# Start-up reordering: normalisation constants loaded from the sync queue under their own semaphore, and the mixer-constant preparation on the vector engine moved into the prologue

A Trainium2 kernel in raw Bass, reviewed for correctness before it was run.

## The reference

~~~python
import jax, jax.numpy as jnp
from jax import lax
import numpy as np
D_MODEL = 2048
BATCH = 1
SEQ = 256
DEPTH = 2
MIX_WIDTH = D_MODEL
EPS = 1e-6
LRU_WIDTH = MIX_WIDTH // 2
LRU_BLOCKS = 8
LRU_BLOCK_W = LRU_WIDTH // LRU_BLOCKS
CONV_W = 4
LRU_C = 8.0
MLSTM_WIDTH = MIX_WIDTH // 2
MLSTM_HEADS = 4
MLSTM_DV = MLSTM_WIDTH // MLSTM_HEADS
MLSTM_DK = MLSTM_DV // 2
MLSTM_QK = MLSTM_HEADS * MLSTM_DK
MLSTM_CHUNK = 128
AB_IN = 2 * LRU_WIDTH + 2 * MLSTM_QK + 2 * MLSTM_WIDTH + 2 * MLSTM_HEADS
SB_HEADS = 16
SB_HEAD_DIM = MIX_WIDTH // SB_HEADS
SB_BLOCK = 128
FFN_HIDDEN = ((8 * D_MODEL // 3 + 255) // 256) * 256
kernel_name = "hybrid_rglru_mlstm_stickbreaking_adaln"
def rmsnorm(x, g):
    xf = x.astype(jnp.float32)
    y = xf * lax.rsqrt(jnp.mean(xf * xf, axis=-1, keepdims=True) + EPS)
    return (y * g.astype(jnp.float32)).astype(x.dtype)
def causal_depthwise_conv(x, w, b):
    C = x.shape[-1]
    y = lax.conv_general_dilated(x, w[:, None, :], window_strides=(1,), padding=[(CONV_W - 1, 0)],
                                 dimension_numbers=("NWC", "WIO", "NWC"), feature_group_count=C)
    return y + b
def _linear_recurrence_combine(e1, e2):
    a1, b1 = e1
    a2, b2 = e2
    return a1 * a2, a2 * b1 + b2
def rglru(x, gate_w, gate_b, lam):
    B, S, _ = x.shape
    xb = x.reshape(B, S, LRU_BLOCKS, LRU_BLOCK_W)
    g = jnp.einsum("bsnd,gnde->gbsne", xb, gate_w).reshape(2, B, S, LRU_WIDTH) + gate_b[:, None, None, :]
    r = jax.nn.sigmoid(g[0])
    i = jax.nn.sigmoid(g[1])
    log_a = LRU_C * r * jax.nn.log_sigmoid(lam)
    a = jnp.exp(log_a)
    u = jnp.sqrt(-jnp.expm1(2.0 * log_a)) * (i * x)
    _, h = lax.associative_scan(_linear_recurrence_combine, (a, u), axis=1)
    return h
def mlstm_chunkwise(q, k, v, ig, fg):
    B, S, H, _ = q.shape
    L = MLSTM_CHUNK
    NC = S // L
    def chunks(t):
        t = t.reshape((B, NC, L, H) + t.shape[3:])
        return jnp.moveaxis(jnp.moveaxis(t, 1, 0), 3, 2)
    qc = chunks(q)
    kc = chunks(k * (MLSTM_DK ** -0.5))
    vc = chunks(v)
    lic = chunks(ig)
    lfc = chunks(jax.nn.log_sigmoid(fg))
    causal = jnp.tril(jnp.ones((L, L), dtype=bool))
    def step(carry, xs):
        C, n, m = carry
        qb, kb, vb, li, lf = xs
        bcum = jnp.cumsum(lf, axis=-1)
        Dm = jnp.where(causal, bcum[..., :, None] - bcum[..., None, :] + li[..., None, :], -jnp.inf)
        m_inter = bcum + m[..., None]
        m_t = jnp.maximum(m_inter, jnp.max(Dm, axis=-1))
        w_intra = jnp.exp(Dm - m_t[..., None])
        w_inter = jnp.exp(m_inter - m_t)
        s = jnp.einsum("bhtd,bhsd->bhts", qb, kb) * w_intra
        num = jnp.einsum("bhts,bhsv->bhtv", s, vb) + w_inter[..., None] * jnp.einsum("bhvd,bhtd->bhtv", C, qb)
        den = jnp.sum(s, axis=-1) + w_inter * jnp.einsum("bhd,bhtd->bht", n, qb)
        h = num / jnp.maximum(jnp.abs(den), jnp.exp(-m_t))[..., None]
        b_last = bcum[..., -1]
        gk = b_last[..., None] - bcum + li
        m_new = jnp.maximum(b_last + m, jnp.max(gk, axis=-1))
        decay = jnp.exp(b_last + m - m_new)
        wk = jnp.exp(gk - m_new[..., None])
        C_new = decay[..., None, None] * C + jnp.einsum("bhs,bhsv,bhsd->bhvd", wk, vb, kb)
        n_new = decay[..., None] * n + jnp.einsum("bhs,bhsd->bhd", wk, kb)
        return (C_new, n_new, m_new), h
    init = (jnp.zeros((B, H, MLSTM_DV, MLSTM_DK), jnp.float32),
            jnp.zeros((B, H, MLSTM_DK), jnp.float32),
            jnp.zeros((B, H), jnp.float32))
    _, hs = lax.scan(step, init, (qc, kc, vc, lic, lfc))
    return jnp.transpose(hs, (1, 0, 3, 2, 4)).reshape(B, S, H, MLSTM_DV)
def rglru_mlstm_mixer(h, w_in, w_out, conv_w, conv_b, gate_w, gate_b, lam, m_gate_b, m_norm_g):
    B, S, _ = h.shape
    f32 = jnp.float32
    proj = (h @ w_in).astype(f32)
    cuts = np.cumsum([LRU_WIDTH, LRU_WIDTH, MLSTM_QK, MLSTM_QK, MLSTM_WIDTH, MLSTM_WIDTH, MLSTM_HEADS])
    xa, ya, q, k, v, o, ig, fg = jnp.split(proj, cuts, axis=-1)
    xa = causal_depthwise_conv(xa, conv_w.astype(f32), conv_b.astype(f32))
    out_a = rglru(xa, gate_w.astype(f32), gate_b.astype(f32), lam.astype(f32)) * jax.nn.gelu(ya)
    mgb = m_gate_b.astype(f32)
    hb = mlstm_chunkwise(q.reshape(B, S, MLSTM_HEADS, MLSTM_DK), k.reshape(B, S, MLSTM_HEADS, MLSTM_DK),
                         v.reshape(B, S, MLSTM_HEADS, MLSTM_DV), ig + mgb[0], fg + mgb[1])
    hb = hb * lax.rsqrt(jnp.mean(hb * hb, axis=-1, keepdims=True) + EPS)
    hb = hb * m_norm_g.astype(f32).reshape(MLSTM_HEADS, MLSTM_DV)
    out_b = hb.reshape(B, S, MLSTM_WIDTH) * jax.nn.sigmoid(o)
    mix = jnp.concatenate([out_a, out_b], axis=-1).astype(h.dtype)
    return mix @ w_out
def _stick_breaking_block(qb, kp, vp, start):
    z = jnp.einsum("bhtd,bhsd->bhts", qb, kp) * (SB_HEAD_DIM ** -0.5)
    t_idx = start + jnp.arange(qb.shape[2])
    s_idx = jnp.arange(kp.shape[2])
    mask = s_idx[None, :] < t_idx[:, None]
    log_omb = jnp.where(mask, -jax.nn.softplus(z), 0.0)
    rev = lax.cumsum(log_omb, axis=3, reverse=True)
    log_A = jax.nn.log_sigmoid(z) + (rev - log_omb)
    A = jnp.where(mask, jnp.exp(log_A), 0.0)
    return jnp.einsum("bhts,bhsd->bhtd", A, vp)
def stick_breaking_mixer(h, w_qkv, w_out):
    B, S, _ = h.shape
    qkv = (h @ w_qkv).astype(jnp.float32).reshape(B, S, 3, SB_HEADS, SB_HEAD_DIM)
    qkv = jnp.transpose(qkv, (2, 0, 3, 1, 4))
    q, k, v = qkv[0], qkv[1], qkv[2]
    outs = []
    for start in range(0, S, SB_BLOCK):
        end = start + SB_BLOCK
        outs.append(_stick_breaking_block(q[:, :, start:end], k[:, :, :end], v[:, :, :end], start))
    o = jnp.concatenate(outs, axis=2)
    o = jnp.transpose(o, (0, 2, 1, 3)).reshape(B, S, SB_HEADS * SB_HEAD_DIM).astype(h.dtype)
    return o @ w_out
def swiglu(h, w1, w3, w2):
    return (jax.nn.silu(h @ w1) * (h @ w3)) @ w2
def setup_inputs(seed: int = 0) -> dict:
    key = jax.random.key(seed)
    ks = jax.random.split(key, 24)
    f32 = jnp.float32
    ne, no = (DEPTH + 1) // 2, DEPTH // 2
    def nrm(k, shape, scale):
        return jax.random.normal(k, shape, f32) * scale
    u = jax.random.uniform(ks[13], (ne, LRU_WIDTH), f32, 0.9, 0.999)
    mlstm_gate_b = jnp.stack([nrm(ks[14], (ne, MLSTM_HEADS), 0.1),
                              jax.random.uniform(ks[15], (ne, MLSTM_HEADS), f32, 3.0, 6.0)], axis=1)
    return {
        "x": nrm(ks[0], (BATCH, SEQ, D_MODEL), 1.0),
        "c": nrm(ks[1], (BATCH, D_MODEL), 1.0),
        "ada_w": nrm(ks[2], (DEPTH, 2, D_MODEL, 3 * D_MODEL), 0.5 * D_MODEL ** -0.5),
        "ada_b": nrm(ks[3], (DEPTH, 2, 3 * D_MODEL), 0.02),
        "norm_g": 1.0 + nrm(ks[4], (DEPTH, 2, D_MODEL), 0.02),
        "final_g": 1.0 + nrm(ks[5], (D_MODEL,), 0.02),
        "ffn_w1": nrm(ks[6], (DEPTH, D_MODEL, FFN_HIDDEN), D_MODEL ** -0.5),
        "ffn_w3": nrm(ks[7], (DEPTH, D_MODEL, FFN_HIDDEN), D_MODEL ** -0.5),
        "ffn_w2": nrm(ks[8], (DEPTH, FFN_HIDDEN, D_MODEL), FFN_HIDDEN ** -0.5),
        "ab_w_in": nrm(ks[9], (ne, D_MODEL, AB_IN), D_MODEL ** -0.5),
        "ab_w_out": nrm(ks[10], (ne, MIX_WIDTH, D_MODEL), MIX_WIDTH ** -0.5),
        "lru_conv_w": nrm(ks[11], (ne, CONV_W, LRU_WIDTH), CONV_W ** -0.5),
        "lru_conv_b": nrm(ks[12], (ne, LRU_WIDTH), 0.02),
        "lru_gate_w": nrm(ks[16], (ne, 2, LRU_BLOCKS, LRU_BLOCK_W, LRU_BLOCK_W), LRU_BLOCK_W ** -0.5),
        "lru_gate_b": nrm(ks[17], (ne, 2, LRU_WIDTH), 0.02),
        "lru_lambda": jnp.log(u) - jnp.log1p(-u),
        "mlstm_gate_b": mlstm_gate_b,
        "mlstm_norm_g": 1.0 + nrm(ks[18], (ne, MLSTM_WIDTH), 0.02),
        "sb_w_qkv": nrm(ks[19], (no, D_MODEL, 3 * SB_HEADS * SB_HEAD_DIM), D_MODEL ** -0.5),
        "sb_w_out": nrm(ks[20], (no, SB_HEADS * SB_HEAD_DIM, D_MODEL), (SB_HEADS * SB_HEAD_DIM) ** -0.5),
    }
def reference(x, c, ada_w, ada_b, norm_g, final_g, ffn_w1, ffn_w3, ffn_w2,
              ab_w_in, ab_w_out, lru_conv_w, lru_conv_b, lru_gate_w, lru_gate_b, lru_lambda,
              mlstm_gate_b, mlstm_norm_g, sb_w_qkv, sb_w_out):
    c_act = jax.nn.silu(c)
    for layer in range(DEPTH):
        j = layer // 2
        shift, scale, gate = jnp.split(c_act @ ada_w[layer, 0] + ada_b[layer, 0], 3, axis=-1)
        hn = rmsnorm(x, norm_g[layer, 0]) * (1.0 + scale[:, None, :]) + shift[:, None, :]
        if layer % 2 == 0:
            y = rglru_mlstm_mixer(hn, ab_w_in[j], ab_w_out[j], lru_conv_w[j], lru_conv_b[j],
                                  lru_gate_w[j], lru_gate_b[j], lru_lambda[j],
                                  mlstm_gate_b[j], mlstm_norm_g[j])
        else:
            y = stick_breaking_mixer(hn, sb_w_qkv[j], sb_w_out[j])
        x = x + gate[:, None, :] * y
        shift, scale, gate = jnp.split(c_act @ ada_w[layer, 1] + ada_b[layer, 1], 3, axis=-1)
        hn = rmsnorm(x, norm_g[layer, 1]) * (1.0 + scale[:, None, :]) + shift[:, None, :]
        x = x + gate[:, None, :] * swiglu(hn, ffn_w1[layer], ffn_w3[layer], ffn_w2[layer])
    return rmsnorm(x, final_g)
_drawn_inputs = setup_inputs
def setup_inputs(seed=0):
    import zlib
    import numpy as np
    out = dict(_drawn_inputs(seed))
    spreads = {}
    factors = {'norm_g': 4.498,
     'final_g': 7.544,
     'lru_conv_b': 8.0,
     'lru_gate_b': 8.0,
     'mlstm_norm_g': 27.36}
    for name, (base, spread) in spreads.items():
        noise = np.random.default_rng([zlib.crc32(name.encode()), seed]).standard_normal(out[name].shape)
        drawn = base * np.exp(spread * noise) if base else spread * noise
        out[name] = __import__('jax').numpy.asarray(drawn.astype(out[name].dtype))
    for name, factor in factors.items():
        out[name] = (out[name] * factor).astype(out[name].dtype)
    return out
~~~

## The kernel before

This version passed the check below.

Parts that the change does not touch are left out, as marked.

~~~python
from contextlib import ExitStack
import concourse.bass as bass
from concourse import mybir
ALU = mybir.AluOpType
ACT = mybir.ActivationFunctionType
AX = mybir.AxisListType
F32 = mybir.dt.float32
F32R = mybir.dt.float32r
P = 128
T = 256
D = 2048
KT = D // P
FFN = 5632
FT = FFN // P
EPS = 1e-6
HM = 4
DK = 128
DV = 256
DH = 128
LT = 8
LRU_C = 8.0
GROUPS = [16, 16, 12]
CH = 4
HALF = D // 2
HK = KT // 2
NEVER = -1e30
CREDIT = 4
EARLY = 2 * KT
UP = [2 * n // CH for n in GROUPS]
DOWN = KT // CH
FFN_BODIES = sum(UP) + DOWN * len(GROUPS)
# ... lines 32 to 37 left out
BODIES = FFN1 + FFN_BODIES
LAST_UPDATE = [None, OUT0, FFN0 + FFN_BODIES - DOWN, OUT1, BODIES - DOWN]
UPDATES = {"out0": 0, "down0": KT, "out1": KT * 4, "down1": KT * 5}
STORED = {"x_branch": (0, 4, 0, 4, 1.0), "y_branch": (8, 4, 8, 4, 1.0), "qk": (0, 4, 16, 4, 1.0),
          "o": (8, 4, 24, 4, 1.0), "q": (0, 0, 32, 8, float(DH) ** -0.5), "k": (4, 0, 36, 8, 1.0)}
TOKENS = ("v", "vs")
def run_stream(eng, body, between):
# ... lines 45 to 47 left out
    def ffn(first, layer):
# ... lines 49 to 66 left out
        else:
# ... lines 68 to 71 left out
            bodies(b + UP[2] + 2, DOWN - 2, down + "short", q=2, i0=2)
    between("start", None)
    between("prologue", None)
    between("norm", 0)
    body(IN0, "x_branch", 0, 0, 16, 4, True)
    body(IN0 + 1, "x_branch", 0, 1, 18, 4)
    between("lru", None)
    bodies(IN0 + 2, 2, "y_branch", 20, 4)
    between("gelu", None)
    bodies(IN0 + 4, 2, "qk", 24, 4)
    bodies(IN0 + 6, 2, "v", 28, 4)
    between("gates", None)
    bodies(IN0 + 8, 2, "o", 32, 4)
    between("mlstm", None)
    bodies(OUT0, DOWN, "out0", 36, 2)
    between("norm", 1)
# ... lines 88 to 109 left out
def bass_trunk(nc, xT, c_row, wts, ada, ada_b, norm_g, wgate, conv, lru_w, lru_b, lam, gate_b, mnorm_g, out):
    with ExitStack() as ctx:
        def sb(name, shape, dt=F32):
            return ctx.enter_context(nc.sbuf_tensor(name, shape, dt))
        def sem(name):
            return ctx.enter_context(nc.semaphore(name))
        ps = ctx.enter_context(nc.psum_tensor("ps", [P, 8, 512], F32))
# ... lines 117 to 122 left out
        adaw = sb("adaw", [P, 2, D])
        cact = sb("cact", [P, D])
        work = sb("work", [P, 34, T])
        mod = sb("mod", [P, 12 * KT])
        dots = sb("dots", [P, 4])
        gains = sb("gains", [P, 5, KT])
        slope = sb("slope", [P, KT])
        rstd = sb("rstd", [P, T])
        ones = sb("ones", [P, P])
        minus = sb("minus", [P, P])
        ident = sb("ident", [P, P])
        tri = sb("tri", [P, P])
        shut = sb("shut", [P, 2, P])
        epsb = sb("epsb", [P, 1])
        convw = sb("convw", [P, LT, 5])
        lrub = sb("lrub", [P, 2, LT])
        lamb = sb("lamb", [P, LT])
        lamt = sb("lamt", [P, 4, LT])
        lruc = sb("lruc", [P, 2, LT])
        mng = sb("mng", [P, 8])
        gb = sb("gb", [HM, 2])
        gtok = sb("gtok", [P, 2, 8])
        gcol = sb("gcol", [P, 2, HM])
        weight_loaded = [sem(f"weight_loaded{s}") for s in range(CH)]
        ada_loaded = [sem(f"ada_loaded{s}") for s in range(2)]
        names = """c_loaded x_loaded small_loaded lru_w_loaded stored
            high_ready low_ready halves_multiplied chunks_evicted half_added half_stored
            unit_done mod_added c_ready consts_ready
            square_step variance_ready std_ready rstd_ready slope_ready scaled_ready
            hn_high_ready hn_ready final_ready
            silu_ready hidden_product hidden_high hidden_ready
            gate_w_high gate_w_ready lam_abs lam_exp lam_ready
            conv_ready lru_gates_ready lru_a_ready lru_in_gated lru_root_in lru_roots lru_state gelu_ready
            mixer_low
            gates_summed gate_tokens gate_rows forget_abs forget_exp forget_log
            decay_rows gate_cols gate_cols_read m_scores_raw m_weights m_floor m_scored m_products m_den_abs m_normed
            m_squared m_meansq m_roots m_rstd o_ready m_out m_high
            s_scores s_abs s_exp1 s_log s_softplus s_masked s_logits s_probs
            s_out s_high s_low dve_chain act_chain pool_chain""".split()
        S = {n: sem(n) for n in names}
        XA, XC, GW, W8 = (work[:, i:i + 8, :] for i in (0, 8, 16, 24))
        def flat(ap):
            return ap.rearrange("p a t -> p (a t)")
        def work_tile(i):
            return flat(work[:, bass.ds(i, 1), :])
        vtok = [flat(work[:, 16 + 4 * j:20 + 4 * j, :]) for j in range(2)]
        def m_weight(h):
            return flat(work[:, 24:27, :])[:, (h % 2) * (T + P):(h % 2 + 1) * (T + P)]
        def m_score(h):
            return flat(work[:, 27 + 2 * (h % 2):29 + 2 * (h % 2), :])
# ... lines 173 to 177 left out
        def s_tmp(w):
            return flat(work[:, 22 + 3 * w:25 + 3 * w, :]).rearrange("p (h n) -> p h n", h=2)
        def row(i):
            return work[0:HM, 26 + i, :]
        squares_sum = work[:, 31, :]
        square = work[:, 32, :]
        wg = mid[:, KT - 1, 0, :].rearrange("p (k h g) -> p k h g", k=KT, h=2)
        wg_raw = work[:, 30, 0:8 * KT].rearrange("p (k g) -> p k g", g=8)
        def mod_vec(i, m=slice(0, KT)):
            return mod[:, i * KT:i * KT + KT][:, m]
        def units_count(v):
            return (v + 1) * KT
        def unit_place(u):
            slot = u % 4
            if slot < 2:
                return adaw[:, slot, :], ada_loaded[slot], u // 4
            return raw[:, slot, :], weight_loaded[slot], u // 4
        EARLY_LOADS = EARLY // 4
        def weight_count(n, s):
            return (n + (EARLY_LOADS if s >= 2 else 0)) * 16 + 16
        block = ctx.enter_context(nc.Block())
        @block.sync
        def _(sp):
            sp.dma_start(cact[:, :], c_row.to_broadcast([P, D])).then_inc(S["c_loaded"], 16)
            def body(n, kind, q, i, pair, units, fresh=False):
                for s in range(CH):
                    if units >= 0:
                        sp.wait_ge(S["low_ready"], n * 8 + 2 * s + 2)
                        sp.dma_start(raw[:, s, :], wts[bass.ds(n * CH + s + CH, 1), :, :].rearrange("a p n -> p (a n)"))\
                          .then_inc(weight_loaded[s], 16)
                    for u in range(s * units // CH, (s + 1) * units // CH):
                        sp.wait_ge(S["unit_done"], pair * 2 + u + 1)
                        sp.dma_start(adaw[:, u % 2, :], ada[bass.ds(pair * 2 + u, 1), :, :].rearrange("a p n -> p (a n)"))\
                          .then_inc(ada_loaded[u % 2], 16)
            def between(name, c):
                if name == "prologue":
                    for u in range(EARLY):
                        place, loaded, before = unit_place(u)
                        if before:
                            sp.wait_ge(S["unit_done"], u - 4 + 3)
                        sp.dma_start(place, ada[u, :, :]).then_inc(loaded, 16)
                        if u == 1:
                            sp.dma_start(x[:, :, :], xT).then_inc(S["x_loaded"], 16)
                        if u == 3:
                            for s in range(2):
                                sp.dma_start(raw[:, s, :], wts[s, :, :]).then_inc(weight_loaded[s], 16)
                    for s in range(2, CH):
                        sp.wait_ge(S["unit_done"], EARLY - CH + s + 3)
                        sp.dma_start(raw[:, s, :], wts[s, :, :]).then_inc(weight_loaded[s], 16)
                if name == "norm" and c == 4:
                    for j in range(4):
                        sp.wait_ge(S["final_ready"], 4 * j + 4)
                        sp.dma_start(out[:, 4 * j:4 * j + 4, :], x[:, 4 * j:4 * j + 4, :]).then_inc(S["stored"], 16)
                    sp.wait_ge(S["stored"], 64)
            run_stream(sp, body, between)
        @block.gpsimd
        def _(pool):
# ... lines 235 to 241 left out
            pool.affine_select(out=tri[:, :], in_=minus[:, :], compare_op=ALU.is_ge, fill=0.0, base=0,
                               pattern=[[-1, P]], channel_multiplier=1).then_inc(S["consts_ready"], 1)
            for j, compare in enumerate((ALU.is_gt, ALU.is_ge)):
                pool.affine_select(out=shut[:, j, :], in_=shut[:, j, :], compare_op=compare, fill=0.0, base=0,
                                   pattern=[[-1, P]], channel_multiplier=1).then_inc(S["consts_ready"], 1)
            def squares(norm):
# ... lines 248 to 250 left out
                else:
                    pool.wait_ge(S["x_loaded"], 16)
                pool.memset(squares_sum, 0.0).then_inc(S["square_step"], 1)
                with pool.Fori(0, KT) as m:
# ... lines 255 to 259 left out
                    pool.wait_ge(S["square_step"], m * 2 + 33 * norm + 2)
                    pool.tensor_tensor(squares_sum, squares_sum, square, ALU.add).then_inc(S["square_step"], 1)
            def between(name, c):
                if name == "norm":
# ... lines 264 to 280 left out
        def _(act):
# ... lines 282 to 287 left out
            def body(n, kind, q, i, pair, units, fresh=False):
                for s in range(CH):
                    if units >= 0 or s < 2:
                        split(*split_lead(n, s))
                    if kind in STORED:
                        first, tiles, number, numbers, factor = STORED[kind]
                        act.wait_ge(S["halves_multiplied"], n * 8 + 2 * s + 2 + CREDIT)
                        act.activation(work_tile(i * tiles + (first + s)), ps[:, s, T:2 * T], ACT.Copy, scale=factor)\
                           .then_inc(S["half_stored"], 1)
                    if kind[:2] == "up" and s % 2:
                        act.wait_ge(S["chunks_evicted"], n * CH + s + CREDIT)
                        act.activation(work[:, 2 + s // 2, :], work[:, s // 2, :], ACT.Silu).then_inc(S["silu_ready"], 1)
            def norm(i):
                act.wait_ge(S["variance_ready"], i + 1)
                act.wait_ge(S["consts_ready"], 5)
                if i:
                    act.wait_ge(S["hn_ready"], KT * i)
                act.activation(rstd[:, :], ps[:, 7, 0:T], ACT.Sqrt, scale=1.0 / D, bias=epsb[:, 0:1]).then_inc(S["std_ready"], 1)
                if i < 4:
                    for k in range(KT):
                        act.wait_ge(S["scaled_ready"], KT * i + k + 1)
                        act.activation(hn[:, k, 0, :], work[:, k, :], ACT.Identity, bias=mod_vec(3 * i)[:, k:k + 1])\
                           .then_inc(S["hn_high_ready"], 1)
            def between(name, c):
                if name == "start":
                    for k, (dst, src) in enumerate(((gains[:, :, :], norm_g), (mod[:, :], ada_b), (wg_raw[:, :, :], wgate),
                                                    (convw[:, :, :], conv), (lrub[:, :, :], lru_b), (lamb[:, :], lam),
                                                    (gb[:, :], gate_b), (mng[:, :], mnorm_g))):
                        act.dma_start(dst, src).then_inc(S["small_loaded"], 16)
                    act.dma_start(flat(GW), lru_w).then_inc(S["lru_w_loaded"], 16)
                    act.wait_ge(S["c_loaded"], 16)
                    act.activation(cact[:, :], cact[:, :], ACT.Silu).then_inc(S["c_ready"], 1)
                    act.wait_ge(S["small_loaded"], 16 * 8)
                    act.activation(wg[:, :, 0, :], wg_raw[:, :, :], ACT.Copy).then_inc(S["gate_w_high"], 1)
                    act.wait_ge(S["lam_abs"], 1)
                    act.activation(lamt[:, 1, :], lamt[:, 0, :], ACT.Exp, scale=-1.0).then_inc(S["lam_exp"], 1)
                elif name == "norm" and c:
                    norm(c)
                elif name == "prologue":
                    split(0, 0)
                    split(0, 1)
                    norm(0)
                elif name == "lru":
                    act.wait_ge(S["lam_ready"], 1)
                    for n in range(LT):
                        bank = ps[:, 4 + n % 2, :]
                        act.wait_ge(S["lru_gates_ready"], n + 1)
                        act.activation(W8[:, n, :], bank[:, 0:T], ACT.Tanh, scale=0.5,
                                       bias=lrub[:, 0, n:n + 1]).then_inc(S["act_chain"], 1)
                        act.activation(bank[:, T:2 * T], bank[:, T:2 * T], ACT.Tanh, scale=0.5,
                                       bias=lrub[:, 1, n:n + 1])
                        act.wait_ge(S["act_chain"], 2 * n + 1)
                        act.activation(XA[:, n, :], W8[:, n, :], ACT.Exp, scale=lruc[:, 0, n:n + 1],
                                       bias=lruc[:, 0, n:n + 1]).then_inc(S["act_chain"], 1)
                        act.wait_ge(S["act_chain"], 2 * n + 2)
                        act.activation(W8[:, n, :], W8[:, n, :], ACT.Tanh, scale=lruc[:, 1, n:n + 1],
                                       bias=lruc[:, 1, n:n + 1]).then_inc(S["lru_a_ready"], 1)
                    act.wait_ge(S["lru_root_in"], LT)
                    act.activation(flat(W8), flat(W8), ACT.Sqrt).then_inc(S["lru_roots"], 1)
# ... lines 347 to 401 left out
        def _(dve):
            links = [0]
            def link(ins):
                links[0] += 1
                ins.then_inc(S["dve_chain"], 1)
                dve.wait_ge(S["dve_chain"], links[0])
            def split(n, s):
                for h in range(2):
                    dve.wait_ge(S["high_ready"], n * 8 + 2 * s + h + 1)
                    half = (2 * s + h) % 4
                    dve.tensor_tensor(wlow[:, half, :], raw[:, s, h * HALF:(h + 1) * HALF], whigh[:, half, :].bitcast(F32),
                                      ALU.subtract).then_inc(S["low_ready"], 1)
            def add_unit(place, u, first):
                if u == 0 and first is not None:
                    dve.wait_ge(S["mod_added"], first)
                dve.tensor_tensor_reduce(out=place, in0=place, in1=cact[:, :], scale=1.0, scalar=0.0, op0=ALU.mult,
                                         op1=ALU.add, accum_out=dots[:, u:u + 1]).then_inc(S["unit_done"], 1)
            def add_to_mod(first, units):
                dve.wait_ge(S["unit_done"], first + units + 2)
                columns = mod[:, bass.ds(first, units)]
                dve.tensor_tensor(columns, columns, dots[:, 0:units], ALU.add).then_inc(S["mod_added"], units)
            def units_of(pair, units, s):
                for u in range(s * units // CH, (s + 1) * units // CH):
                    dve.wait_ge(ada_loaded[u % 2], (pair + (u // 2 - EARLY // 2 + EARLY_LOADS)) * 16 + 16)
                    add_unit(adaw[:, u % 2, :], u, pair * 2)
            def halves_sum(s):
                return ps[:, s, :].rearrange("p (h t) -> p t h", h=2)
            def sum_halves(dst, s):
                dve.tensor_reduce(dst, halves_sum(s), AX.X, ALU.add).then_inc(S["chunks_evicted"], 1)
            def update_x(n, s, kind, q, i):
                norm = {"out0": 0, "down0": 1, "out1": 2, "down1": 3}[kind]
                count = q * KT + i * CH + UPDATES[kind] + s
                m = bass.ds(i * CH + s, 1)
                gate = mod[:, bass.ds(i * CH + (s + (3 * norm + 2) * KT), 1)]
                dve.wait_ge(S["mod_added"], units_count(3 * norm + 2))
                tmp = work[:, 8 + s, :]
                xm = x[:, m, :].rearrange("p a t -> p (a t)")
                dve.scalar_tensor_tensor(tmp, ps[:, s, 0:T], gate, xm, ALU.mult, ALU.add).then_inc(S["half_added"], 1)
                dve.wait_ge(S["half_added"], count + 1)
                dve.scalar_tensor_tensor(xm, ps[:, s, T:2 * T], gate, tmp, ALU.mult, ALU.add).then_inc(S["chunks_evicted"], 1)
            def body(n, kind, q, i, pair, units, fresh=False):
                for s in range(CH):
# ... lines 444 to 446 left out
                    if kind in STORED:
                        first, tiles, number, numbers, factor = STORED[kind]
                        dst = work_tile(i * tiles + (first + s))
                        dve.wait_ge(S["half_stored"], i * numbers + (number + s + 1))
                        dve.scalar_tensor_tensor(dst, ps[:, s, 0:T], factor, dst, ALU.mult, ALU.add).then_inc(S["chunks_evicted"], 1)
                    elif kind in TOKENS:
                        if s < 2:
                            dve.wait_ge(S["chunks_evicted"], n * CH + s + CREDIT)
                            dve.sem_inc(S["chunks_evicted"], 1)
                        elif s == 3:
                            for j in range(2):
                                dst = s_vtok[:, j, :] if kind == "vs" else vtok[j][:, bass.ds(i * 512, 512)]
                                dve.tensor_copy(dst, ps[:, 2 + j, :]).then_inc(S["chunks_evicted"], 1)
                    elif kind[:2] == "up":
                        j = s // 2
                        if s % 2 == 0:
                            sum_halves(work[:, j, :], s)
                            units_of(pair, units, s)
                        else:
                            layer = int(kind[2])
                            tile = i * 2 + j
                            count = q * GROUPS[0] + i * 2 + (layer * FT + j)
                            sum_halves(work[:, 4 + j, :], s)
                            units_of(pair, units, s)
                            dve.wait_ge(S["silu_ready"], count + 1)
                            dve.wait_ge(S["chunks_evicted"], n * CH + s + 1 + CREDIT)
                            dve.tensor_tensor(work[:, 6 + j, :], work[:, 2 + j, :], work[:, 4 + j, :], ALU.mult)\
                               .then_inc(S["hidden_product"], 1)
                            dve.wait_ge(S["hidden_product"], count + 1)
                            high = mid[:, bass.ds(tile, 1), 0, :].rearrange("p a t -> p (a t)")
                            low = mid[:, bass.ds(tile, 1), 1, :].rearrange("p a t -> p (a t)")
                            dve.tensor_copy(high, work[:, 6 + j, :]).then_inc(S["hidden_high"], 1)
                            dve.wait_ge(S["hidden_high"], count + 1)
                            dve.tensor_tensor(low, work[:, 6 + j, :], high.bitcast(F32), ALU.subtract).then_inc(S["hidden_ready"], 1)
                    else:
                        update_x(n, s, kind.replace("short", ""), q, i)
                    if kind[:2] != "up":
                        units_of(pair, units, s)
                if units > 0:
                    add_to_mod(pair * 2, units)
            def rstd_of(i):
                dve.wait_ge(S["std_ready"], i + 1)
                dve.reciprocal(rstd[:, :], rstd[:, :]).then_inc(S["rstd_ready"], 1)
                dve.wait_ge(S["rstd_ready"], i + 1)
            def scaled(i, k):
                dve.scalar_tensor_tensor(work[:, k, :], x[:, k, :], slope[:, k:k + 1], rstd[:, :], ALU.mult, ALU.mult)\
                   .then_inc(S["scaled_ready"], 1)
            def low(i, k):
                dve.wait_ge(S["hn_high_ready"], KT * i + k + 1)
                dve.scalar_tensor_tensor(hn[:, k, 1, :], work[:, k, :], mod_vec(3 * i)[:, k:k + 1],
                                         hn[:, k, 0, :].bitcast(F32), ALU.add, ALU.subtract).then_inc(S["hn_ready"], 1)
            def norm(i):
                if i < 4:
                    dve.wait_ge(S["mod_added"], units_count(3 * i + 1))
                    dve.scalar_tensor_tensor(slope[:, :], mod_vec(3 * i + 1), 1.0, gains[:, i, :], ALU.add, ALU.mult)\
                       .then_inc(S["slope_ready"], 1)
                rstd_of(i)
                if i == 4:
                    for k in range(KT):
                        dve.scalar_tensor_tensor(x[:, k, :], x[:, k, :], gains[:, 4, k:k + 1], rstd[:, :],
                                                 ALU.mult, ALU.mult).then_inc(S["final_ready"], 1)
                    return
                dve.wait_ge(S["slope_ready"], i + KT)
                for k in range(KT):
                    scaled(i, k)
                    if k:
                        low(i, k - 1)
                low(i, KT - 1)
            def between(name, c):
                if name == "start":
                    dve.sem_inc(S["unit_done"], 2)
                    dve.sem_inc(S["chunks_evicted"], CREDIT)
                    dve.sem_inc(S["s_low"], 2)
                    dve.wait_ge(S["small_loaded"], 16 * 8)
                    dve.scalar_tensor_tensor(lamt[:, 0, :], lamb[:, :], -1.0, lamb[:, :], ALU.mult, ALU.max).then_inc(S["lam_abs"], 1)
                    dve.wait_ge(S["gate_w_high"], 1)
                    dve.tensor_tensor(wg[:, :, 1, :], wg_raw[:, :, :], wg[:, :, 0, :].bitcast(F32), ALU.subtract)\
                       .then_inc(S["gate_w_ready"], 1)
                    dve.tensor_scalar(lrub[:, :, :], lrub[:, :, :], 0.5, None, ALU.mult)
                    dve.tensor_scalar(mng[:, :], mng[:, :], 0.5, None, ALU.mult)
                    dve.wait_ge(S["lam_exp"], 1)
                    e, t, s, s2 = lamt[:, 1, :], lamt[:, 2, :], lamt[:, 0, :], lamt[:, 3, :]
                    link(dve.tensor_scalar(t, e, 2.0, None, ALU.add))
                    link(dve.reciprocal(t, t))
                    link(dve.tensor_tensor(s, e, t, ALU.mult))
                    link(dve.tensor_tensor(s2, s, s, ALU.mult))
                    link(dve.tensor_scalar(t, s2, 1.0 / 15, None, ALU.mult))
                    for k in (13, 11, 9, 7, 5, 3):
                        link(dve.scalar_tensor_tensor(t, t, 1.0 / k, s2, ALU.add, ALU.mult))
                    link(dve.scalar_tensor_tensor(t, t, 1.0, s, ALU.add, ALU.mult))
                    link(dve.tensor_scalar(s2, lamb[:, :], 0.0, None, ALU.min))
                    link(dve.scalar_tensor_tensor(t, t, -2.0, s2, ALU.mult, ALU.add))
                    dve.tensor_scalar(lruc[:, 0, :], t, LRU_C / 2, None, ALU.mult)
                    dve.tensor_scalar(lruc[:, 1, :], t, -LRU_C / 2, None, ALU.mult).then_inc(S["lam_ready"], 1)
                    dve.wait_ge(S["c_ready"], 1)
                elif name == "prologue":
                    normed = 0
                    for k in range(KT):
                        if k == 3:
                            split(0, 0)
                            split(0, 1)
                        for u in (2 * k, 2 * k + 1):
                            place, loaded, before = unit_place(u)
                            dve.wait_ge(loaded, before * 16 + 16)
                            add_unit(place, u % 4, u or None)
                        columns = mod[:, k:k + KT + 1:KT]
                        dve.wait_ge(S["unit_done"], 2 * k + 2 + 2)
                        dve.tensor_tensor(columns, columns, dots[:, u % 4 - 1:u % 4 + 1], ALU.add).then_inc(S["mod_added"], 2)
                        dve.wait_ge(S["mod_added"], 2 * k + 2)
                        dve.scalar_tensor_tensor(slope[:, k:k + 1], mod_vec(1)[:, k:k + 1], 1.0, gains[:, 0, k:k + 1],
                                                 ALU.add, ALU.mult).then_inc(S["slope_ready"], 1)
                        if k == 7:
                            rstd_of(0)
                        for _ in range(2 if k >= 7 else 0):
                            if normed <= k:
                                dve.wait_ge(S["slope_ready"], normed + 1)
                                scaled(0, normed)
                                if normed:
                                    low(0, normed - 1)
                                normed += 1
                    low(0, KT - 1)
                elif name == "norm" and c:
                    norm(c)
                elif name == "lru":
                    dve.wait_ge(S["chunks_evicted"], (IN0 + 2) * CH + CREDIT)
                    for n in range(LT):
                        link(dve.tensor_scalar(XC[:, n, :], XA[:, n, :], convw[:, n, 3:4], convw[:, n, 4:5], ALU.mult, ALU.add))
                        for back in (1, 2, 3):
                            ins = dve.scalar_tensor_tensor(XC[:, n, back:T], XA[:, n, 0:T - back], convw[:, n, 3 - back:4 - back],
                                                           XC[:, n, back:T], ALU.mult, ALU.add)
                            if back < 3:
                                link(ins)
                        ins.then_inc(S["conv_ready"], 1)
                    for n in range(LT):
                        bank = ps[:, 4 + n % 2, :]
                        dve.wait_ge(S["lru_a_ready"], n + 1)
                        dve.wait_ge(S["conv_ready"], LT)
                        dve.scalar_tensor_tensor(XC[:, n, :], bank[:, T:2 * T], 1.0, XC[:, n, :], ALU.add, ALU.mult)\
                           .then_inc(S["lru_in_gated"], 1)
                        link(dve.tensor_tensor(bank[:, 0:T], XA[:, n, :], XA[:, n, :], ALU.mult))
                        dve.scalar_tensor_tensor(W8[:, n, :], bank[:, 0:T], 1.0, W8[:, n, :], ALU.add, ALU.mult)\
                           .then_inc(S["lru_root_in"], 1)
                    dve.wait_ge(S["lru_roots"], 1)
                    dve.wait_ge(S["lru_in_gated"], LT)
                    link(dve.scalar_tensor_tensor(flat(XC), flat(W8), 0.5, flat(XC), ALU.mult, ALU.mult))
                    for n in range(LT):
                        dve.tensor_tensor_scan(W8[:, n, :], XA[:, n, :], XC[:, n, :], 0.0, ALU.mult, ALU.add)\
                           .then_inc(S["lru_state"], 1)
                    dve.wait_ge(S["lru_state"], LT)
                elif name == "gelu":
                    dve.wait_ge(S["gelu_ready"], 1)
                    link(dve.tensor_tensor(flat(W8), flat(W8), flat(XC), ALU.mult))
                    link(dve.tensor_copy(mid[:, 0:8, 0, :], W8[:, :, :]))
                    dve.tensor_tensor(mid[:, 0:8, 1, :], W8[:, :, :], mid[:, 0:8, 0, :].bitcast(F32), ALU.subtract)\
                       .then_inc(S["mixer_low"], 1)
                    dve.wait_ge(S["mixer_low"], 1)
                elif name == "gates":
                    dve.wait_ge(S["gates_summed"], 1)
                    for j in range(2):
                        ins = dve.tensor_reduce(gtok[:, j, :], ps[:, 5, 16 * j:16 * j + 16].rearrange("p (h t) -> p t h", h=2),
                                                AX.X, ALU.add)
                    ins.then_inc(S["gate_tokens"], 1)
                    dve.wait_ge(S["gate_rows"], 1)
                    dve.tensor_scalar(row(3), ps[0:HM, 4, 0:T], gb[:, 0:1], None, ALU.add)
                    dve.memset(row(4), 0.0)
                    link(dve.tensor_scalar(row(0), ps[0:HM, 4, T:2 * T], gb[:, 1:2], None, ALU.add))
                    dve.scalar_tensor_tensor(row(1), row(0), -1.0, row(0), ALU.mult, ALU.max).then_inc(S["forget_abs"], 1)
                    link(dve.tensor_scalar(row(0), row(0), 0.0, None, ALU.min))
                    dve.wait_ge(S["forget_log"], 1)
                    link(dve.tensor_tensor(row(0), row(0), row(2), ALU.subtract))
                    dve.wait_ge(S["consts_ready"], 5)
                    link(dve.tensor_tensor_scan(row(2), row(0), row(4), 0.0, ALU.add, ALU.add))
                    link(dve.tensor_tensor(row(5), row(3), row(2), ALU.subtract))
                    link(dve.tensor_tensor_scan(row(1), row(5), row(5), 0.0, ALU.max, ALU.max))
                    dve.tensor_scalar(row(6), row(1), -1.0, None, ALU.mult)
                    dve.scalar_tensor_tensor(row(7), row(2), -1.0, row(1), ALU.mult, ALU.subtract)\
                       .then_inc(S["decay_rows"], 1)
                    dve.wait_ge(S["gate_cols"], 1)
                    dve.tensor_copy(gcol[:, :, :], ps[:, 6, 0:2 * HM].rearrange("p (a h) -> p a h", a=2)).then_inc(S["gate_cols_read"], 1)
                elif name == "mlstm":
# ... lines 627 to 632 left out
                    def normed(h):
                        f = m_floor_row(h)
                        dve.wait_ge(S["m_den_abs"], h + 1)
                        link(dve.tensor_tensor(f, ps[:, 2, (h % 2) * T:(h % 2) * T + T], f, ALU.max))
                        link(dve.reciprocal(f, f))
                        dve.tensor_tensor(work[:, h:h + 5:4, :], ps[:, h % 2, :].rearrange("p (a t) -> p a t", a=2),
                                          f.rearrange("p (a t) -> p a t", a=1).to_broadcast([P, 2, T]), ALU.mult)\
                           .then_inc(S["m_normed"], 1)
                    scored(0)
                    for h in range(1, HM):
                        scored(h) if h == 1 else None
                        normed(h - 1)
                        if h + 1 < HM:
# ... lines 646 to 649 left out
                    for v in range(2):
                        o = XC[:, v:8:2, :]
                        ins = dve.scalar_tensor_tensor(o, o, 1.0, work[:, 4 * v:4 * v + 4, :], ALU.add, ALU.mult)
                    link(ins)
                    dve.wait_ge(S["m_roots"], 1)
                    link(dve.reciprocal(flat(work[:, 24:28, :]), flat(work[:, 24:28, :])))
                    for j in range(8):
                        dve.scalar_tensor_tensor(XC[:, j, :], XC[:, j, :], mng[:, j:j + 1], work[:, 24 + j // 2, :],
                                                 ALU.mult, ALU.mult).then_inc(S["m_out"], 1)
                    dve.wait_ge(S["m_high"], 1)
                    dve.tensor_tensor(mid[:, 8:16, 1, :], XC[:, :, :], mid[:, 8:16, 0, :].bitcast(F32), ALU.subtract)\
                       .then_inc(S["mixer_low"], 1)
                elif name == "scores":
                    for w in range(2):
                        z = ps[:, 4 + 2 * w:6 + 2 * w, 0:T + P]
                        dve.wait_ge(S["s_log"], c * 2 + w + 1)
                        dve.scalar_tensor_tensor(s_soft(w), z, 0.0, s_tmp(w), ALU.max, ALU.add).then_inc(S["s_softplus"], 1)
                elif name == "values":
                    for w in range(2):
                        dve.wait_ge(S["s_high"], c * 2 + w + 1)
                        m = mid[:, bass.ds(c * 4 + 2 * w, 2), :, :]
                        dve.tensor_tensor(m[:, :, 1, :], ps[:, 4 + 2 * w, :].rearrange("p (h t) -> p h t", h=2),
                                          m[:, :, 0, :].bitcast(F32), ALU.subtract).then_inc(S["s_low"], 1)
            run_stream(dve, body, between)
        @block.tensor
        def _(pe):
# ... lines 676 to 733 left out
            def between(name, c):
# ... lines 735 to 739 left out
                elif name == "lru":
                    pe.wait_ge(S["lru_w_loaded"], 16)
                    gw = flat(GW).rearrange("p (g n e) -> p g n e", g=2, n=LT)
                    for n in range(LT):
# ... lines 744 to 749 left out
                elif name == "gates":
                    pe.wait_ge(S["gate_w_ready"], 1)
                    pe.wait_ge(S["lru_root_in"], LT)
                    for j in range(2):
# ... lines 754 to 770 left out
                elif name == "mlstm":
# ... lines 772 to 775 left out
                    def scores(h):
# ... lines 777 to 787 left out
                        pe.matmul(ps[:, 6, T:T + P], k[:, P:T], q[:, P:T], start=True, stop=True).then_inc(S["m_scores_raw"], 1)
                    def causal(dst, lhs, score):
                        pe.matmul(dst, lhs[0], score[:, 0:T], start=True, stop=False, skip_group_check=True)
                        return pe.matmul(dst[:, P:T], lhs[1], score[:, T:T + P], start=False, stop=True, skip_group_check=True)
# ... lines 792 to 855 left out
def kernel(x, c, ada_w, ada_b, norm_g, final_g, ffn_w1, ffn_w3, ffn_w2, ab_w_in, ab_w_out, lru_conv_w, lru_conv_b,
# ... lines 857 to 912 left out
    args = {name: nc.dram_tensor(name + "_dram", a.shape, mybir.dt.from_np(a.dtype), kind="ExternalInput").ap()
            for name, a in data.items()}
    out = nc.dram_tensor("out_dram", (P, KT, T), F32, kind="ExternalOutput").ap()
# ... lines 916 to 919 left out
~~~

## The change

The change shortens the time before the first adaLN dot products can run. The two tables the first norm needs, `mod` and `gains`, are now loaded from the sync queue under `norm_consts_loaded`. The scalar engine computes `silu(c)` before it issues the remaining small loads. The mixer-only arithmetic (gate-weight low half, log-sigmoid of lambda, halved biases) is gathered in `mixer_constants()` and runs inside the vector engine's prologue, so it no longer delays the first units.

~~~diff
--- before.py
+++ after.py
@@ -144,9 +144,9 @@
         gtok = sb("gtok", [P, 2, 8])
         gcol = sb("gcol", [P, 2, HM])
         weight_loaded = [sem(f"weight_loaded{s}") for s in range(CH)]
         ada_loaded = [sem(f"ada_loaded{s}") for s in range(2)]
-        names = """c_loaded x_loaded small_loaded lru_w_loaded stored
+        names = """c_loaded norm_consts_loaded x_loaded small_loaded lru_w_loaded stored
             high_ready low_ready halves_multiplied chunks_evicted half_added half_stored
             unit_done mod_added c_ready consts_ready
             square_step variance_ready std_ready rstd_ready slope_ready scaled_ready
             hn_high_ready hn_ready final_ready
@@ -198,8 +198,10 @@
         block = ctx.enter_context(nc.Block())
         @block.sync
         def _(sp):
             sp.dma_start(cact[:, :], c_row.to_broadcast([P, D])).then_inc(S["c_loaded"], 16)
+            sp.dma_start(mod[:, :], ada_b).then_inc(S["norm_consts_loaded"], 16)
+            sp.dma_start(gains[:, :, :], norm_g).then_inc(S["norm_consts_loaded"], 16)
             def body(n, kind, q, i, pair, units, fresh=False):
                 for s in range(CH):
                     if units >= 0:
                         sp.wait_ge(S["low_ready"], n * 8 + 2 * s + 2)
@@ -309,16 +311,15 @@
                         act.activation(hn[:, k, 0, :], work[:, k, :], ACT.Identity, bias=mod_vec(3 * i)[:, k:k + 1])\
                            .then_inc(S["hn_high_ready"], 1)
             def between(name, c):
                 if name == "start":
-                    for k, (dst, src) in enumerate(((gains[:, :, :], norm_g), (mod[:, :], ada_b), (wg_raw[:, :, :], wgate),
-                                                    (convw[:, :, :], conv), (lrub[:, :, :], lru_b), (lamb[:, :], lam),
-                                                    (gb[:, :], gate_b), (mng[:, :], mnorm_g))):
+                    act.wait_ge(S["c_loaded"], 16)
+                    act.activation(cact[:, :], cact[:, :], ACT.Silu).then_inc(S["c_ready"], 1)
+                    for dst, src in ((wg_raw[:, :, :], wgate), (convw[:, :, :], conv), (lrub[:, :, :], lru_b), (lamb[:, :], lam),
+                                     (gb[:, :], gate_b), (mng[:, :], mnorm_g)):
                         act.dma_start(dst, src).then_inc(S["small_loaded"], 16)
                     act.dma_start(flat(GW), lru_w).then_inc(S["lru_w_loaded"], 16)
-                    act.wait_ge(S["c_loaded"], 16)
-                    act.activation(cact[:, :], cact[:, :], ACT.Silu).then_inc(S["c_ready"], 1)
-                    act.wait_ge(S["small_loaded"], 16 * 8)
+                    act.wait_ge(S["small_loaded"], 16 * 6)
                     act.activation(wg[:, :, 0, :], wg_raw[:, :, :], ACT.Copy).then_inc(S["gate_w_high"], 1)
                     act.wait_ge(S["lam_abs"], 1)
                     act.activation(lamt[:, 1, :], lamt[:, 0, :], ACT.Exp, scale=-1.0).then_inc(S["lam_exp"], 1)
                 elif name == "norm" and c:
@@ -483,8 +484,30 @@
                     if kind[:2] != "up":
                         units_of(pair, units, s)
                 if units > 0:
                     add_to_mod(pair * 2, units)
+            def mixer_constants():
+                dve.wait_ge(S["small_loaded"], 16 * 6)
+                dve.scalar_tensor_tensor(lamt[:, 0, :], lamb[:, :], -1.0, lamb[:, :], ALU.mult, ALU.max).then_inc(S["lam_abs"], 1)
+                dve.wait_ge(S["gate_w_high"], 1)
+                dve.tensor_tensor(wg[:, :, 1, :], wg_raw[:, :, :], wg[:, :, 0, :].bitcast(F32), ALU.subtract)\
+                   .then_inc(S["gate_w_ready"], 1)
+                dve.tensor_scalar(lrub[:, :, :], lrub[:, :, :], 0.5, None, ALU.mult)
+                dve.tensor_scalar(mng[:, :], mng[:, :], 0.5, None, ALU.mult)
+                dve.wait_ge(S["lam_exp"], 1)
+                e, t, s, s2 = lamt[:, 1, :], lamt[:, 2, :], lamt[:, 0, :], lamt[:, 3, :]
+                link(dve.tensor_scalar(t, e, 2.0, None, ALU.add))
+                link(dve.reciprocal(t, t))
+                link(dve.tensor_tensor(s, e, t, ALU.mult))
+                link(dve.tensor_tensor(s2, s, s, ALU.mult))
+                link(dve.tensor_scalar(t, s2, 1.0 / 15, None, ALU.mult))
+                for k in (13, 11, 9, 7, 5, 3):
+                    link(dve.scalar_tensor_tensor(t, t, 1.0 / k, s2, ALU.add, ALU.mult))
+                link(dve.scalar_tensor_tensor(t, t, 1.0, s, ALU.add, ALU.mult))
+                link(dve.tensor_scalar(s2, lamb[:, :], 0.0, None, ALU.min))
+                link(dve.scalar_tensor_tensor(t, t, -2.0, s2, ALU.mult, ALU.add))
+                dve.tensor_scalar(lruc[:, 0, :], t, LRU_C / 2, None, ALU.mult)
+                dve.tensor_scalar(lruc[:, 1, :], t, -LRU_C / 2, None, ALU.mult).then_inc(S["lam_ready"], 1)
             def rstd_of(i):
                 dve.wait_ge(S["std_ready"], i + 1)
                 dve.reciprocal(rstd[:, :], rstd[:, :]).then_inc(S["rstd_ready"], 1)
                 dve.wait_ge(S["rstd_ready"], i + 1)
@@ -516,36 +539,17 @@
                 if name == "start":
                     dve.sem_inc(S["unit_done"], 2)
                     dve.sem_inc(S["chunks_evicted"], CREDIT)
                     dve.sem_inc(S["s_low"], 2)
-                    dve.wait_ge(S["small_loaded"], 16 * 8)
-                    dve.scalar_tensor_tensor(lamt[:, 0, :], lamb[:, :], -1.0, lamb[:, :], ALU.mult, ALU.max).then_inc(S["lam_abs"], 1)
-                    dve.wait_ge(S["gate_w_high"], 1)
-                    dve.tensor_tensor(wg[:, :, 1, :], wg_raw[:, :, :], wg[:, :, 0, :].bitcast(F32), ALU.subtract)\
-                       .then_inc(S["gate_w_ready"], 1)
-                    dve.tensor_scalar(lrub[:, :, :], lrub[:, :, :], 0.5, None, ALU.mult)
-                    dve.tensor_scalar(mng[:, :], mng[:, :], 0.5, None, ALU.mult)
-                    dve.wait_ge(S["lam_exp"], 1)
-                    e, t, s, s2 = lamt[:, 1, :], lamt[:, 2, :], lamt[:, 0, :], lamt[:, 3, :]
-                    link(dve.tensor_scalar(t, e, 2.0, None, ALU.add))
-                    link(dve.reciprocal(t, t))
-                    link(dve.tensor_tensor(s, e, t, ALU.mult))
-                    link(dve.tensor_tensor(s2, s, s, ALU.mult))
-                    link(dve.tensor_scalar(t, s2, 1.0 / 15, None, ALU.mult))
-                    for k in (13, 11, 9, 7, 5, 3):
-                        link(dve.scalar_tensor_tensor(t, t, 1.0 / k, s2, ALU.add, ALU.mult))
-                    link(dve.scalar_tensor_tensor(t, t, 1.0, s, ALU.add, ALU.mult))
-                    link(dve.tensor_scalar(s2, lamb[:, :], 0.0, None, ALU.min))
-                    link(dve.scalar_tensor_tensor(t, t, -2.0, s2, ALU.mult, ALU.add))
-                    dve.tensor_scalar(lruc[:, 0, :], t, LRU_C / 2, None, ALU.mult)
-                    dve.tensor_scalar(lruc[:, 1, :], t, -LRU_C / 2, None, ALU.mult).then_inc(S["lam_ready"], 1)
+                    dve.wait_ge(S["norm_consts_loaded"], 32)
                     dve.wait_ge(S["c_ready"], 1)
                 elif name == "prologue":
                     normed = 0
                     for k in range(KT):
                         if k == 3:
                             split(0, 0)
                             split(0, 1)
+                            mixer_constants()
                         for u in (2 * k, 2 * k + 1):
                             place, loaded, before = unit_place(u)
                             dve.wait_ge(loaded, before * 16 + 16)
                             add_unit(place, u % 4, u or None)
~~~

## The check

The check is the build for the chip, then a run in the instruction-level simulator with its race detector on. The run must end, and the outputs must be finite and agree with the reference within bounds. The ways it can end:

A. it passes
B. a data race: two accesses to the same memory (SBUF, PSUM or DRAM) that nothing orders, a PSUM bank conflict among them
C. a semaphore race: a wait that different increments can meet, or an increment or clear that is not ordered with a wait and can change what the wait sees
D. deadlock or hang: instructions wait on each other for ever, whether the build finds the cycle, the simulator stops, or the run times out
E. NaN or inf turns up in an output or on the way
F. wrong values: finite, but they differ from the reference by more than the check allows
G. a read of memory that was never written or still holds another tile's data, or an access out of bounds
H. the build refuses the kernel: no space, an operand or instruction that the hardware rules do not allow, or a check of the builder such as low-precision accumulation
I. the chip stops the program with an error

## The review, before the run

**Riskiest place: the order of ACT's "start" against DVE's "prologue".** `run_stream` calls `between("start", None)` and then `between("prologue", None)` for every engine that runs it, ACT and DVE among them, and each of these executes its stream in that order.

ACT's "start" still ends as follows:
- It waits on `small_loaded` for 96.
- It writes `wg[:, :, 0, :]`, which increments `gate_w_high`.
- It executes `act.wait_ge(S["lam_abs"], 1)`.
- It runs the Exp that increments `lam_exp`.

Only after that does ACT's "prologue" run `split(0, 0)`, `split(0, 1)` and `norm(0)`.

The only increment of `lam_abs` shown is on DVE, in `mixer_constants()`. It used to sit in DVE's "start", ahead of everything in the prologue. Now it is called at `k == 3`, after `split(0, 0)` and `split(0, 1)`.

DVE's `split(0, 0)` begins with `dve.wait_ge(S["high_ready"], n * 8 + 2 * s + h + 1)`, which is `high_ready >= 1`. It then subtracts `whigh` from `raw`. The body of ACT's `split` is in omitted lines. By its calls and its role as DVE's counterpart it is what writes `whigh` and increments `high_ready`. Its first call is in ACT's prologue, behind the `lam_abs` wait.

**Trace with numbers.**
- DVE passes `norm_consts_loaded` 32 and `c_ready` 1, then runs k = 0, 1, 2, which is units 0 to 5. `unit_done` reaches 2 + 6 = 8.
- At k = 3 DVE waits for `high_ready` 1, which is still 0.
- ACT holds at `lam_abs` 1, which is still 0.
- DVE's `lam_abs` instruction lies after four `high_ready` waits (1, 2, 3, 4). All four increments come from ACT code behind the `lam_abs` wait.
- SP's loop waits `unit_done >= u - 1`, so it issues loads through u = 9 and stops at u = 10, which needs 9.
- Pool can finish the squares, and PE then has no weights to multiply. No other engine shown increments `lam_abs`.

The cycle is closed: ACT waits for DVE's `lam_abs`, and DVE waits for ACT's `high_ready`. Calling `mixer_constants()` before the two splits, or moving ACT's `lam_abs` wait and Exp after its splits, would open it.

**Checked and found safe.**
- `norm_consts_loaded`: two DMAs of 16 and one wait for 32, so the full count means both landed. DVE waits before any use of `mod` or `gains`. ACT reads `mod` as a bias only after `scaled_ready`, which follows that wait.
- `small_loaded`: six DMAs remain on it, and both waiters ask for `16 * 6`. No old `16 * 8` wait is visible.
- `cact`: ACT waits `c_loaded` 16 before the Silu, and DVE waits `c_ready`.
- `dve_chain`: `links[0]` counts in trace order. No `link` runs in the prologue before `mixer_constants()`, so values still match program order.
- `wg_raw` lies in `work[:, 30]`. Pool's squares use tiles 31 and 32, and the prologue's `scaled` writes tiles 0 to 15, starting at k = 7. The later read of `wg_raw` by DVE therefore meets no overwrite.
- `GW` covers tiles 16 to 23 and is untouched by the prologue.
- `wg` is in `mid[:, KT - 1]`, which the prologue does not use. PE waits `gate_w_ready` before reading it.
- `lamt`, `lruc`: ACT waits `lam_ready` in "lru". `lrub` is halved before the `lam_ready` increment on the same engine, as before.
- Arithmetic, shapes and dtypes in the moved block are unchanged. One more semaphore stays below the 256 on the core, of which some are reserved.

**Least trust:** the `if k == 3:` block of DVE's prologue, taken with `act.wait_ge(S["lam_abs"], 1)` in ACT's "start". The one doubt is the omitted body of ACT's `split`. Another producer of `high_ready` would break the cycle, but nothing shown suggests one.

Chances: A 3%, B 1%, C 1%, D 93%, E 0.5%, F 0.5%, G 0.5%, H 0.4%, I 0.1%.

Forecast: D

## The result

The version deadlocked.

~~~text
DeadlockException: Deadlock detected!
simulate(): machine quiescent with 19 timeline(s) still parked — deadlock:
  core 0 I-1807: parked on SemWait { wait: SyncWait { sync_type: semaphore, id: 115, ant_name: Some("chunks_evicted"), wait_mode: sem_ge_imm, wait_value: Some(45), wait_reg: None }, receive_overhead_ns: 35 }
  core 0 I-1809: parked on DeviceAcquire { device: Engine { engine: Pool, component: WAIT_STAGE }, role: OTHER, parts: DeviceParts { mask: 65535, mode: 0 } }
  core 0 I-1975: parked on SemWait { wait: SyncWait { sync_type: semaphore, id: 137, ant_name: Some("lam_abs"), wait_mode: sem_ge_imm, wait_value: Some(1), wait_reg: None }, receive_overhead_ns: 8 }
  core 0 I-1977: parked on DeviceAcquire { device: Engine { engine: Activation, component: WAIT_STAGE }, role: OTHER, parts: DeviceParts { mask: 65535, mode: 0 } }
  core 0 I-4071: parked on SemWait { wait: SyncWait { sync_type: semaphore, id: 112, ant_name: Some("high_ready"), wait_mode: sem_ge_imm, wait_value: Some(1), wait_reg: None }, receive_overhead_ns: 7 }
  core 0 I-4073: parked on DeviceAcquire { device: Engine { engine: DVE, component: WAIT_STAGE }, role: OTHER, parts: DeviceParts { mask: 65535, mode: 0 } }
  core 0 I-4075: parked on DeviceAcquire { device: Engine { engine: DVE, component: WAIT_STAGE }, role: OTHER, parts: DeviceParts { mask: 65535, mode: 0 } }
  core 0 I-4077: parked on DeviceAcquire { device: Engine { engine: DVE, component: WAIT_STAGE }, role: OTHER, parts: DeviceParts { mask: 65535, mode: 0 } }
  core 0 I-4079: parked on DeviceAcquire { device: Engine { engine: DVE, component: WAIT_STAGE }, role: OTHER, parts: DeviceParts { mask: 65535, mode: 0 } }
  core 0 I-4081: parked on DeviceAcquire { device: Engine { engine: DVE, component: WAIT_STAGE }, role: OTHER, parts: DeviceParts { mask: 65535, mode: 0 } }
  core 0 I-4082: parked on DeviceAcquire { device: Engine { engine: DVE, component: WAIT_STAGE }, role: OTHER, parts: DeviceParts { mask: 65535, mode: 0 } }
  core 0 I-4083: parked on DeviceAcquire { device: Engine { engine: DVE, component: WAIT_STAGE }, role: OTHER, parts: DeviceParts { mask: 65535, mode: 0 } }
  core 0 I-4085: parked on DeviceAcquire { device: Engine { engine: DVE, component: WAIT_STAGE }, role: OTHER, parts: DeviceParts { mask: 65535, mode: 0 } }
  core 0 I-4093: parked on DeviceAcquire { device: Engine { engine: DVE, component: ISSUE_QUEUE }, role: OTHER, parts: DeviceParts { mask: 65535, mode: 0 } }
  core 0 I-75: parked on SemWait { wait: SyncWait { sync_type: semaphor
~~~

## The repair

A later version passed the same check. Against the failing version:

~~~diff
--- before.py
+++ after.py
@@ -540,21 +540,21 @@
                     dve.sem_inc(S["unit_done"], 2)
                     dve.sem_inc(S["chunks_evicted"], CREDIT)
                     dve.sem_inc(S["s_low"], 2)
                     dve.wait_ge(S["norm_consts_loaded"], 32)
                     dve.wait_ge(S["c_ready"], 1)
                 elif name == "prologue":
                     normed = 0
                     for k in range(KT):
                         if k == 3:
+                            mixer_constants()
                             split(0, 0)
                             split(0, 1)
-                            mixer_constants()
                         for u in (2 * k, 2 * k + 1):
                             place, loaded, before = unit_place(u)
                             dve.wait_ge(loaded, before * 16 + 16)
                             add_unit(place, u % 4, u or None)
                         columns = mod[:, k:k + KT + 1:KT]
                         dve.wait_ge(S["unit_done"], 2 * k + 2 + 2)
                         dve.tensor_tensor(columns, columns, dots[:, u % 4 - 1:u % 4 + 1], ALU.add).then_inc(S["mod_added"], 2)
                         dve.wait_ge(S["mod_added"], 2 * k + 2)
                         dve.scalar_tensor_tensor(slope[:, k:k + 1], mod_vec(1)[:, k:k + 1], 1.0, gains[:, 0, k:k + 1],
~~~

## Why

**The fault.** The change moved DVE's signal `lam_abs` behind a wait that, as far as the printed code shows, only ACT's later code can meet. Each engine runs its own instruction stream in order, on ACT and DVE with "start" before "prologue".

**ACT, in code order.**
1. In "start" it waits for `small_loaded` at `16 * 6`, writes `wg[:, :, 0, :]` and increments `gate_w_high`.
2. It executes `act.wait_ge(S["lam_abs"], 1)`, then the Exp that increments `lam_exp`.
3. In "prologue" it runs `split(0, 0)` and `split(0, 1)`. The body of ACT's `split` is left out. The calls and DVE's matching wait point to it as the producer of `high_ready`.

**DVE, in code order.**
1. In "start" it adds its three credits, then waits for `norm_consts_loaded` at 32 and `c_ready` at 1.
2. In "prologue" it runs k = 0, 1 and 2, which is units 0 to 5.
3. At `k == 3` it calls `split(0, 0)`. With n, s and h all 0, `dve.wait_ge(S["high_ready"], n * 8 + 2 * s + h + 1)` asks for 1.
4. The four waits of the two splits ask for `high_ready` 1, 2, 3 and 4. Only after them does `mixer_constants()` issue the instruction that increments `lam_abs`.

ACT at its step 2 therefore waits for DVE's instruction after step 4. DVE at its step 3 waits for ACT's step 3, which comes after ACT's step 2. Neither semaphore can leave 0.

**The message.** It shows both ends: a wait on `lam_abs` with `wait_value: Some(1)`, and one on `high_ready` with `wait_value: Some(1)`. The lines parked on the Activation and DVE `WAIT_STAGE` are consistent with later instructions queued behind these two. The wait on `chunks_evicted` at 45 stands next to a Pool line. `chunks_evicted` is incremented by DVE after its prologue, apart from the initial credit of 4, so that wait is a consequence of the stall.

In the version before, `lam_abs` was incremented in DVE's "start", before any `high_ready` wait. ACT's wait in its own "start" was then always met.

**The repair.** It moves one line: `mixer_constants()` now stands before the two splits. Besides the waits of `link` on DVE's own `dve_chain` it has three waits, and these need nothing of ACT beyond its "start":
- `small_loaded` at 96 comes from DMAs that ACT issued earlier.
- `gate_w_high` is incremented before ACT's `lam_abs` wait.
- `lam_exp` follows that wait, and DVE has issued the `lam_abs` instruction before it waits for `lam_exp`.

ACT then leaves "start" and runs its splits, and DVE's `high_ready` waits are met. This removes the cycle itself; it does not silence the check. The repaired version passed.

**Lines with nothing to do with it.** The repair keeps the following unchanged, and passes with them:
- the two loads on the sync queue and `norm_consts_loaded`;
- the earlier Silu on ACT;
- the small loads cut from eight to six;
- the text of `mixer_constants()`.

Moving ACT's `lam_abs` wait and Exp after its two splits should also open the cycle (not run).

**Not settled.** The message is cut off, so not all 19 parked timelines can be read. The body of ACT's `split` is not shown. Nothing shown tells whether the repaired order is faster than the version before the change.

## On a chip

A chip would hang too: the two waits are in the instruction streams themselves, and no timing can meet either of them. This rests on the code and on the Trainium skill: its architecture page says engines run separate streams joined only by semaphores, and "Debugging Trainium Hangs" names unsatisfiable semaphore waits as a usual cause of a kernel hang. It was not run on a chip.

## The review in hindsight

The review was right in both the letter and the mechanism. The deciding step was to list ACT's "start" and "prologue" in order and set them beside the moved DVE block: "DVE's `lam_abs` instruction lies after four `high_ready` waits (1, 2, 3, 4). All four increments come from ACT code behind the `lam_abs` wait." The simulator's message lists the `lam_abs` wait and the first of the `high_ready` waits as parked, each with value 1.

It also named the cure that was later applied: "Calling `mixer_constants()` before the two splits". It marked the omitted body of ACT's `split` as the one open doubt.

One sentence is looser than the rest: "Pool can finish the squares, and PE then has no weights to multiply." PE's waits are in omitted lines, so the second half cannot be checked. The `chunks_evicted` wait at 45, listed next to a Pool line, is consistent with the first half: Pool past its first squares and held at a later wait. The conclusion does not depend on it.

## What to carry to other kernels

When a block that increments a semaphore moves later in one engine's stream, find every engine that waits on that semaphore and list what those engines do after the wait. If the moved block now stands behind a wait on any of that later work, and no other increment can meet either wait, the two engines deadlock, even though every count still adds up. A handshake that goes back and forth, such as `lam_abs` and then `lam_exp`, should be checked in both directions at its new place.
